# A change to a kernel

A Trainium2 kernel in raw Bass for eight cores. Each change is traced through the code before it is run; then its result is given, and at the end why.

## The inputs

From the reference program:

~~~python
D_MODEL = 2048
BATCH = 4
SEQ = 4096
DEPTH = 1
MEM_LEN = 256
POOL_WIDTH = D_MODEL // 2
POOL_WINDOWS = (2, 4, 8, 16)
POOL_GROUPS = len(POOL_WINDOWS)
POOL_GROUP_DIM = POOL_WIDTH // POOL_GROUPS
SGU_WIDTH = D_MODEL // 2
SGU_CHUNK = 128
SGU_HEADS = 8
SGU_HEAD_DIM = SGU_WIDTH // SGU_HEADS
XATTN_HEADS = 4
XATTN_HEAD_DIM = D_MODEL // 8
XATTN_WIDTH = XATTN_HEADS * XATTN_HEAD_DIM
BRANCH_WIDTHS = (POOL_WIDTH, SGU_WIDTH, XATTN_WIDTH)
MIX_WIDTH = POOL_WIDTH + SGU_WIDTH + XATTN_WIDTH
IN_SPLITS = (POOL_WIDTH, POOL_WIDTH, SGU_WIDTH, SGU_WIDTH, SGU_WIDTH, XATTN_WIDTH, XATTN_WIDTH)
IN_WIDTH = sum(IN_SPLITS)
EPS = 1e-6
kernel_name = "hybrid_pool_sgu_memxattn_layer"
def setup_inputs(seed: int = 0) -> dict:
    key = jax.random.key(seed)
    ks = jax.random.split(key, 16)
    f32 = jnp.float32
    nrm = lambda k, shape, s: jax.random.normal(k, shape, f32) * s
    return {
        "x": nrm(ks[0], (BATCH, SEQ, D_MODEL), 1.0),
        "mem": nrm(ks[1], (BATCH, MEM_LEN, D_MODEL), 1.0),
        "norm_pre": 1.0 + nrm(ks[2], (DEPTH, D_MODEL), 0.05),
        "w_in": nrm(ks[3], (DEPTH, D_MODEL, IN_WIDTH), D_MODEL ** -0.5),
        "pool_w": nrm(ks[4], (DEPTH, POOL_GROUPS, POOL_GROUP_DIM, POOL_GROUP_DIM), POOL_GROUP_DIM ** -0.5),
        "pool_scale": 1.0 + nrm(ks[5], (DEPTH, POOL_WIDTH), 0.1),
        "sgu_ln_g": 1.0 + nrm(ks[6], (DEPTH, SGU_WIDTH), 0.05),
        "sgu_ln_b": nrm(ks[7], (DEPTH, SGU_WIDTH), 0.02),
        "sgu_w": nrm(ks[8], (DEPTH, SGU_HEADS, SGU_CHUNK, SGU_CHUNK), SGU_CHUNK ** -0.5),
        "sgu_b": 1.0 + nrm(ks[9], (DEPTH, SGU_HEADS, SGU_CHUNK), 0.1),
        "mem_norm": 1.0 + nrm(ks[10], (D_MODEL,), 0.05),
        "w_kv": nrm(ks[11], (DEPTH, D_MODEL, 2 * XATTN_WIDTH), D_MODEL ** -0.5),
        "branch_norm": 1.0 + nrm(ks[12], (DEPTH, MIX_WIDTH), 0.05),
        "w_out": nrm(ks[13], (DEPTH, MIX_WIDTH, D_MODEL), MIX_WIDTH ** -0.5),
        "norm_post": 1.0 + nrm(ks[14], (DEPTH, D_MODEL), 0.05),
    }
~~~

## The kernel

This version passes the check below. Parts that the changes do not touch are left out, as marked.

~~~python
import numpy as np
import ml_dtypes
from contextlib import ExitStack
import concourse.bass as bass
import concourse.mybir as mybir
from concourse.bass_utils import run_bass_kernel_spmd
F32 = mybir.dt.float32
BF16 = mybir.dt.bfloat16
AF = mybir.ActivationFunctionType
ALU = mybir.AluOpType
AX = mybir.AxisListType
D = 2048
# ... lines 13 to 45 left out
        before = self.tenant.get(b)
# ... lines 47 to 61 left out
    for br in ("A", "C", "B"):
# ... lines 63 to 78 left out
    for db in range(4):
        for br in range(3):
# ... lines 81 to 115 left out
def build(at):
# ... lines 117 to 306 left out
    def tensor_program(engine):
# ... lines 308 to 510 left out
        def v_half(t, hf, after=None):
# ... lines 512 to 572 left out
        gA, gE, gB, before = {}, {}, {}, []
# ... lines 574 to 617 left out
        def part4(i, tp):
            pe.wait_ge(a_c, ("u2", i, tp))
            prod(i, tp, 7, gA[(i, tp)], False, False)
# ... lines 621 to 633 left out
        for j in range(4):
            i = 2 * j
            for tp in range(2):
# ... lines 637 to 646 left out
                part4(i, tp)
# ... lines 648 to 652 left out
            for tp in range(2):
# ... lines 654 to 658 left out
                part4(i + 1, tp)
# ... lines 660 to 686 left out
        for g in (2, 3):
# ... lines 688 to 696 left out
            part4(i, 0)
# ... lines 698 to 708 left out
            part4(i, 1)
# ... lines 710 to 717 left out
            part4(i + 1, 0)
# ... lines 719 to 724 left out
            part4(i + 1, 1)
            part5(i + 1, 1)
        def scores(hh, tb):
            n = SOFT_AT[(hh, tb)]
            tp, l = divmod(tb, 2)
            i = 12 + 2 * hh
            bs = [seat(("S", n, hb), v_op, ("pn", n, hb)) for hb in range(2)]
            pe.wait_ge(d_kvr[0], 0)
            if l:
                pe.wait_ge(v_c, ("c22", i, tp))
            else:
                pe.wait_ge(v_c, ("c11", i, tp))
                pe.wait_ge(a_c, ("c21", i, tp))
            for hb in range(2):
                for q2 in range(2):
                    q = hb * 2 + q2
                    for dc in range(2):
                        m = mm(psb(bs[hb], q2 * 256, q2 * 256 + 256), lhsT=qd[dc][tb][:, q * 128:(q + 1) * 128],
                               rhs=kT[:, hh * 2 + dc, :], start=dc == 0, stop=dc == 1)
                m.then_inc(*acc.up(("S", n, hb)))
        def pv(hh, tb):
            n = SOFT_AT[(hh, tb)]
            pe.wait_ge(d_kvr[1], 0)
            pe.wait_ge(d_pt[n % 4], n)
            for dc in range(2):
                b = seat(("O", hh, tb, dc), v_tmp, ("ov", hh, tb, dc))
                c0 = hh * 256 + dc * 128
                for mc in range(2):
                    m = mm(psb(b), lhsT=vmem[:, mc, c0:c0 + 128], rhs=pT[n % 4][:, :, mc, :], start=mc == 0, stop=mc == 1)
                m.then_inc(*acc.up(("O", hh, tb, dc)))
            acc.now[("O", hh, tb)] = acc.n
        def c_ss(hh, tb):
            pe.wait_ge(a_stat, ("brs", 2))
            pe.wait_ge(p_sum, ("pc", hh, tb))
            ss(sqp, 1, tb, ("ssC", hh, tb), hh == 3)
        for hh in range(4):
            i = 12 + 2 * hh
            part1(i, 0)
            if hh:
                pv(hh - 1, 3)
                pv(hh - 1, 2)
            part2(i, 0)
            if hh:
                c_ss(hh - 1, 0)
            part3(i, 0)
            if hh == 0:
                w_ss(3, 1)
            part4(i, 0)
            if hh == 0:
                py(3, 3)
                py(3, 2)
            part5(i, 0)
            if hh:
                c_ss(hh - 1, 3)
            else:
                w_ss(3, 0)
            part1(i, 1)
            scores(hh, 1)
            part2(i, 1)
            if hh:
                c_ss(hh - 1, 2)
            part3(i, 1)
            part4(i, 1)
            scores(hh, 0)
            part5(i, 1)
            if hh == 0:
                w_ss(3, 3)
            part1(i + 1, 0)
            if hh == 0:
                w_ss(3, 2)
            scores(hh, 3)
            part2(i + 1, 0)
            part3(i + 1, 0)
            part4(i + 1, 0)
            scores(hh, 2)
            part5(i + 1, 0)
            part1(i + 1, 1)
            if hh < 3:
                pv(hh, 1)
            part2(i + 1, 1)
# ... lines 805 to 820 stand in the diff
            b = seat(("o", half, db, i, br), a_row if br == 0 else (v_row if br == 2 else a_so), (half, db, i, br))
            pe.wait_ge(d_yl[(br, t // 8)], 0)
            if br == 1:
                pe.wait_ge(a_y, (15, t // 4))
            for hf in range(2):
                pe.wait_ge(d_o[s][hf], w)
                for k in range(hf * 4, hf * 4 + 4):
                    m = mm(psb(b), lhsT=yT[:, br * 8 + k, t * 128:(t + 1) * 128], rhs=wo[s][:, k, :], start=k == 0,
                           stop=k == 7)
            m.then_inc(*acc.up(("o", half, db, i, br)))
            acc.now[("wo", w)] = acc.n
        def unit(half, db, i):
            for br in BRO:
                o_mm(half, db, i, br)
        def by_branch(half, db, grp):
# ... lines 836 to 843 stand in the diff
            unit(0, 1, i)
        by_branch(0, 1, [5, 6])
        for br in (0, 2):
            for i in range(7):
                o_mm(0, 2, i, br)
        for db, br in LATE:
            for i in range(2):
                o_mm(0, db, i, br)
        for i in range(2, 6):
            o_mm(0, 2, i, 1)
            for br in BRO:
                o_mm(0, 3, i, br)
        for db, br in LATE:
            o_mm(0, db, 6, br)
        for db in range(2):
            m4 = 4 - 2 * db
            by_branch(1, db, ORDR[:m4])
            for i in ORDR[m4:7]:
                unit(1, db, i)
            by_branch(1, db, ORDR[7:])
        for p, db in LAST_SEQ[:-1]:
            unit(1, db, ORDR[p])
        i = ORDR[8]
        o_mm(1, 3, i, 0)
        o_mm(1, 3, i, 2)
        t, w = tok_of(1, i), WO_AT[(1, 3, 1)]
        s = WO_SLOT[w]
        for h in range(2):
            b = seat(("end", h), a_so, ("end", h))
            for hf in range(2):
                pe.wait_ge(d_o[s][hf], w)
                for k in range(hf * 4, hf * 4 + 4):
                    m = mm(psb(b, 0, 256), lhsT=yT[:, 8 + k, t * 128:(t + 1) * 128], rhs=wo[s][:, k, h * 256:h * 256 + 256],
                           start=k == 0, stop=k == 7)
            m.then_inc(*acc.up(("end", h)))
        _, before = banks.take("tail", None, True)
        banks.now["tail_before"] = (next(n for n, m in marks.items() if m is before[0]), before[1])
    def scalar_program(engine):
        act = Lane(engine)
        fn = engine.activation
        def square(q, src, n, k):
            if q > 1:
                act.wait_ge(acc, ("sum", q - 2))
            if q == 1:
                act.wait_ge(acc, "warm")
            fn(out=sqx[q % 2][:, 0:n].rearrange("p (k t) -> p k t", k=k), in_=src, func=AF.Square).then_inc(
                *a_sq.up(("x", q)))
        def x_square(tb, i):
            act.wait_ge(d_x(tb, i // 2), ("x", tb))
            square(tb * 8 + i, x_v(tb, i // 2)[:, i % 2 * 2:i % 2 * 2 + 2, :], 1024, 2)
        def rstd(bkey, skey, lnkey, n, dst, out):
            act.wait_ge(acc, skey)
            act.wait_ge(v_init, "eps")
            fn(out=dst, in_=psb(banks.of(bkey), 0, n), func=AF.Ln, bias=sc(ST_EPS), scale=1.0 / D).then_inc(
                *a_stat.up(lnkey))
            act.wait_ge(a_stat, lnkey)
            fn(out=dst, in_=dst, func=AF.Exp, scale=-0.5).then_inc(*a_stat.up(out))
        def x_rstd(tb):
            if tb == 2:
                act.wait_ge(v_h, ("n", 0, 15))
            if tb == 3:
                act.wait_ge(v_h, ("n", 1, 15))
            rstd(("ssx", tb), ("sum", tb * 8 + 7), ("ln", tb), 512, rst[tb][:], ("rst", tb))
        def halo_copy(g, cc):
            if g > 1:
                act.wait_ge(v_op, ("dT", g - 2, cc, 3))
            act.wait_ge(acc, ("halo", g, cc))
            engine.copy(out=xa[g % 2][cc][:, 0:16], in_=psb(banks.of(("halo", g, cc)), 0, 16)).then_inc(
                *a_tmp.up(("halo", g, cc)))
        def xa_copy(g, cc, tb):
            if tb:
                act.wait_ge(v_tmp, ("carry", g, cc, tb - 1))
            elif g > 1:
                act.wait_ge(v_op, ("dT", g - 2, cc, 3))
            act.wait_ge(acc, ("A", g, tb, cc))
            engine.copy(out=xa[g % 2][cc][:, 16:528], in_=psb(banks.of(("A", g, tb, cc)))).then_inc(
                *a_tmp.up(("xa", g, cc, tb)))
        y_of = {}
        def silu(bkey, ti, key):
            if ti in y_of:
# ... lines 924 to 1233 left out
        for hh in range(4):
# ... lines 1235 to 1354 left out
        for db in range(2):
# ... lines 1356 to 1361 left out
        for p, db in LAST_SEQ:
# ... lines 1363 to 1376 left out
    def vector_program(engine):
# ... lines 1378 to 1486 left out
                stt(out=tmp[ts + dc][:], in0=psb(banks.of(("py", g, tb, dc))), scalar=cp[:, CP_PSC + ch:CP_PSC + ch + 1],
                    in1=tmp[ts + dc][:], op0=ALU.mult, op1=ALU.mult).then_inc(*v_tmp.up(("mix", g, tb, dc)))
# ... lines 1489 to 1703 left out
        def post(i, tp, w):
            k, d, l = KIND[i], w // 20, int(w in (12, 22))
            tb, g = 2 * tp + l, PAIRS[i][0][1]
            if k == "u":
                if g:
                    dve.wait_ge(a_y, (16 + 2 * (g - 1) + d, tb))
                else:
                    dve.wait_ge(acc, ("v", 15, 1))
            elif k == "x":
                if g == 2:
                    for h in range(5):
                        dve.wait_ge(d_yb[h], 0)
                else:
                    dve.wait_ge(v_op, ("dT", 2, d, 1))
            elif k == "q":
                if g:
                    dve.wait_ge(acc, ("S", SOFT_AT[(g - 1, tb)], 1))
                else:
                    dve.wait_ge(v_op, ("dT", 3, 1, 1))
            elif k in ("ag", "cg"):
                c = (2 if k == "ag" else 4 + 4) * 1
                c = 2 * g + d if k == "ag" else 8 + 2 * g + d
                if tp:
                    dve.wait_ge(a_y, (c, l))
                elif i > 9:
                    dve.wait_ge(a_y, (c - 2, 2 + l))
                else:
                    dve.wait_ge(a_y, (23, 2))
            dve.wait_ge(acc, ({12: "p3", 22: "p7", 11: "p2"}[w], i, tp))
            dve.wait_ge(a_c, ({12: "u2", 22: "s5", 11: "p1"}[w], i, tp))
            src = psb(banks.of(({12: "GE", 22: "GA", 11: "GB"}[w], i, tp)))
            add = {12: tU, 22: tS, 11: tP[i > 11]}[w]
            tt(out=dest(i, tp, w), in0=src, in1=add[:], op=ALU.add).then_inc(*v_c.up((f"c{w}", i, tp)))
# ... lines 1737 to 1772 left out
        for j in range(4):
            i = 2 * j
            for tp in range(2):
# ... lines 1776 to 1778 left out
                post(i, tp, 12)
                u_mult(i, tp, 12)
                post(i, tp, 22)
# ... lines 1782 to 1784 left out
                post(i, tp, 11)
# ... lines 1786 to 1793 left out
            for tp in range(2):
                last21(i - (tp == 0), 1 - tp)
                post(i, tp, 12)
                post(i, tp, 22)
                g_mult(i, tp, 12)
                g_mult(i, tp, 22)
                post(i, tp, 11)
# ... lines 1801 to 1854 left out
                stt(out=G[dc][l][:], in0=psb(banks.of(("py", g, tb, dc))), scalar=cp[:, CP_PSC + ch:CP_PSC + ch + 1],
                    in1=G[dc][l][:], op0=ALU.mult, op1=ALU.mult).then_inc(*v_tmp.up(("mix", g, tb, dc)))
        def posts(i, tp):
            post(i, tp, 12)
            post(i, tp, 22)
            post(i, tp, 11)
            if tp:
                w_sums(i + 1)
        for g in (2, 3):
# ... lines 1864 to 1868 left out
            posts(i, 0)
            if g == 3:
                w_mix(2, 3)
                w_mix(2, 2)
            lev(g, 0, 0)
            posts(i, 1)
            lev(g, 1, 0)
            posts(i + 1, 0)
            lev(g, 0, 1)
            w_mix(g, 1)
            w_mix(g, 0)
            posts(i + 1, 1)
        def soft_a(hh, tb):
            n = SOFT_AT[(hh, tb)]
            k4 = n % 2 * 4
            for hb in range(2):
                c = k4 + hb * 2
                v = psb(banks.of(("S", n, hb))).rearrange("p (h m) -> p h m", h=2)
                dve.wait_ge(acc, ("S", n, hb))
                engine.reduce_max(out=sc(ST_MX + c, 2), in_=v, axis=AX.X).then_inc(*v_stat.up(("mx", n, hb)))
                dve.wait_ge(v_stat, ("mx", n, hb))
                ts_(out=sc(ST_NB + c, 2), in0=sc(ST_MX + c, 2), scalar1=-1.0 / 16, scalar2=None, op0=ALU.mult).then_inc(
                    *v_stat.up(("nb", n, hb)))
        def soft_b(hh, tb):
            n = SOFT_AT[(hh, tb)]
            k4 = n % 2 * 4
            for hb in range(2):
                c = k4 + hb * 2
                v = psb(banks.of(("S", n, hb))).rearrange("p (h m) -> p h m", h=2)
                dve.wait_ge(a_exp, (n, hb))
                engine.reciprocal(out=sc(ST_RI + c, 2), in_=sc(ST_SM + c, 2)).then_inc(*v_stat.up(("ri", n, hb)))
                dve.wait_ge(v_stat, ("ri", n, hb))
                if n > 1:
                    dve.wait_ge(d_pt[(n - 2) % 4], n - 2)
                tt(out=pn[n % 2][:, hb * 2:hb * 2 + 2, :], in0=v, in1=sc(ST_RI + c, 2).unsqueeze(2).to_broadcast([128, 2, 256]),
                   op=ALU.mult).then_inc(*v_op.up(("pn", n, hb)))
        def c_out(hh, tb):
            tp, l = divmod(tb, 2)
            i = 13 + 2 * hh
            for dc in range(2):
                dve.wait_ge(acc, ("O", hh, tb, dc))
                if (dc, l) == (1, 0):
                    dve.wait_ge(a_c, ("c21", i, tp))
                else:
                    dve.wait_ge(a_tmp, (("g12" if l else "g11") if dc == 0 else "g22", i, tp))
                tt(out=G[dc][l][:], in0=psb(banks.of(("O", hh, tb, dc))), in1=G[dc][l][:], op=ALU.mult).then_inc(
                    *v_tmp.up(("ov", hh, tb, dc)))
        for hh in range(4):
            i = 12 + 2 * hh
            if hh:
                c_out(hh - 1, 3)
                c_out(hh - 1, 2)
            else:
                lev(3, 1, 1)
            posts(i, 0)
            if hh == 0:
                w_mix(3, 3)
                w_mix(3, 2)
            if hh == 1:
                branch_recip(0)
                branch_recip(2)
            soft_a(hh, 1)
            post(i, 1, 12)
            post(i, 1, 22)
            soft_b(hh, 1)
            if hh == 0:
                post(i, 1, 11)
            soft_a(hh, 0)
            if hh:
                post(i, 1, 11)
            i += 1
            w_sum(i, "S1")
            w_sum(i, "S2")
            soft_b(hh, 0)
            w_sum(i, "S4")
            w_sum(i, "S3")
            soft_a(hh, 3)
            post(i, 0, 12)
            post(i, 0, 22)
            soft_b(hh, 3)
# ... lines 1949 to 1957 stand in the diff
            c = ST_RBR + br * 16 + tok_of(half, i)
            dve.wait_ge(v_stat, ("rbr", br))
            dve.wait_ge(acc, ("o", half, db, i, br))
            if br == 2:
                dve.wait_ge(a_row, (half, db, i, 0))
            else:
                dve.wait_ge(v_row, (half, db, i, 2))
            ra = row_ap(i, db)
            stt(out=ra, in0=asrow(i, psb(banks.of(("o", half, db, i, br)))), scalar=sc(c), in1=ra, op0=ALU.mult,
                op1=ALU.add).then_inc(*v_row.up((half, db, i, br)))
        def row_scale(half, i):
            t = tok_of(half, i)
            dve.wait_ge(a_so, (half, 3, i, 1))
            engine.reduce_sum(out=sc(ST_FO + t), in_=sc(ST_SO + t * 4, 4), axis=AX.X).then_inc(*v_stat.up(("fo", t)))
            dve.wait_ge(a_stat, ("fr", t))
            engine.reciprocal(out=sc(ST_FR + t), in_=sc(ST_FR + t)).then_inc(*v_stat.up(("fr", t)))
            dve.wait_ge(v_stat, ("fr", t))
            dve.wait_ge(d_gp, 0)
            rf = row_full(i)
            stt(out=rf, in0=rf, scalar=sc(ST_FR + t), in1=asrow(i, gpost[:]), op0=ALU.mult, op1=ALU.mult).then_inc(
                *v_row.up(("final", half, i)))
        waiting = []
        def quarters(n):
            for _ in range(min(n, len(waiting))):
                i, db = waiting.pop(0)
                t, j = tok_of(1, i), XROW[i]
                end = i == ORDR[8] and db == 3
                dve.wait_ge(v_stat, ("fr", t))
                if j == 10:
                    dve.wait_ge(d_xq[db], 0)
                else:
                    dve.wait_ge(d_xr[j], 0)
                if end:
                    dve.wait_ge(v_row, "tail")
                else:
                    dve.wait_ge(p_row, (db, i))
                src = psb(banks.of("tail")) if end else rows[i][:, db, :]
                stt(out=asrow(j, rows[i][:, db, :]), in0=asrow(j, src), scalar=sc(ST_FR + t), in1=row_ap(j, db),
                    op0=ALU.mult, op1=ALU.add).then_inc(*v_row.up(("x", i, db)))
        def unit(half, db, i):
            row(half, db, i, 2)
            quarters(1)
            row(half, db, i, 1)
        def by_branch(half, db, grp):
            if (half, db) == (0, 0):
                branch_recip(1)
            for br in (2, 1):
                for i in grp:
                    row(half, db, i, br)
        by_branch(0, 0, list(range(7)))
        by_branch(0, 1, [0, 1])
        for i in range(2, 5):
            unit(0, 1, i)
        by_branch(0, 1, [5, 6])
        for i in range(7):
            row(0, 2, i, 2)
        for i in range(2):
            row(0, 2, i, 1)
        for br in (2, 1):
            for i in range(2):
                row(0, 3, i, br)
        row_scale(0, 0)
        for i in range(2, 6):
            row(0, 2, i, 1)
            if i < 4:
                row_scale(0, i - 1)
            row(0, 3, i, 2)
            row(0, 3, i, 1)
        row(0, 2, 6, 1)
        row_scale(0, 3)
        row_scale(0, 4)
        row(0, 3, 6, 2)
        row_scale(0, 5)
        row(0, 3, 6, 1)
        row_scale(0, 6)
        for db in range(2):
            m4 = 4 - 2 * db
            by_branch(1, db, ORDR[:m4])
            for i in ORDR[m4:7]:
                unit(1, db, i)
            by_branch(1, db, ORDR[7:])
        pend = []
        for p, db in LAST_SEQ:
# ... lines 2041 to 2236 left out
        for hh in range(4):
# ... lines 2238 to 2299 left out
        for db in range(2):
# ... lines 2301 to 2309 left out
        for p, db in LAST_SEQ:
# ... lines 2311 to 2401 left out
        for hh in range(4):
# ... lines 2403 to 2438 left out
        for db in range(4):
# ... lines 2440 to 2453 left out
        for p, db in LAST_SEQ:
# ... lines 2455 to 2509 left out
    for db in range(4):
        for br in range(3):
# ... lines 2512 to 2537 left out
        b, half = c // 2, c % 2
# ... lines 2539 to 2554 left out
        b, half = c // 2, c % 2
        out[b, half * TC:(half + 1) * TC] = res.results[c]["out"]
    return out
~~~

## The check

Each version is built for the chip and then run in the instruction-level simulator with its race detector on. The run must end, and the outputs must be finite and agree with the reference within bounds. A version can fail by a data race, a semaphore race, a deadlock, NaN or inf, wrong values, a read of memory that it has not written, or a refusal by the build. The simulator fills memory that was never written with NaN and refuses most reads of bytes that still belong to an earlier tile.

## Change 1, to the kernel above

~~~diff
--- before.py
+++ after.py
@@ -805,16 +805,17 @@
             if hh < 3:
                 pv(hh, 0)
             part3(i + 1, 1)
+            part4(i + 1, 1)
             if hh == 3:
                 pv(hh, 1)
                 pv(hh, 0)
-            part4(i + 1, 1)
             part5(i + 1, 1)
-            c_ss(hh, 1)
+            if hh < 3:
+                c_ss(hh, 1)
         close()
+        c_ss(3, 1)
         pv(3, 3)
         pv(3, 2)
-        c_ss(3, 0)
         def o_mm(half, db, i, br):
             t, w = tok_of(half, i), WO_AT[(half, db, br)]
             s = WO_SLOT[w]
@@ -836,8 +837,8 @@
             for br in BRO:
                 for i in grp:
                     o_mm(half, db, i, br)
-                    if (half, db, br) == (0, 0, 0) and i in (2, 4):
-                        c_ss(3, 3 if i == 2 else 2)
+                    if (half, db, br) == (0, 0, 0) and i in (0, 2, 4):
+                        c_ss(3, {0: 0, 2: 3, 4: 2}[i])
         by_branch(0, 0, list(range(7)))
         by_branch(0, 1, [0, 1])
         for i in range(2, 5):
@@ -1949,9 +1950,17 @@
             post(i, 0, 11)
             soft_a(hh, 2)
             soft_b(hh, 2)
-            c_out(hh, 1)
-            c_out(hh, 0)
-            posts(i, 1)
+            if hh < 3:
+                c_out(hh, 1)
+                c_out(hh, 0)
+            else:
+                post(i, 1, 12)
+                post(i, 1, 22)
+                c_out(hh, 1)
+                c_out(hh, 0)
+                post(i, 1, 11)
+            if hh < 3:
+                posts(i, 1)
         c_out(3, 3)
         c_out(3, 2)
         def row(half, db, i, br):
~~~

### Trace

1. The diff, hunk by hunk.
   - PE, end of the `hh` loop: for `hh == 3`, `part4(19, 1)` moves ahead of `pv(3, 1)` and `pv(3, 0)`. For `hh < 3` those two calls already sit earlier, so the order is unchanged there. It touches the product's PSUM bank `gA`, the "O" banks, and waits on `a_c` and `d_pt`.
   - PE, same place: `c_ss(3, 1)` leaves the loop and comes after `close()`, ahead of `pv(3, 3)`. `c_ss(3, 0)` leaves that spot.
   - PE, `by_branch`: `c_ss(3, 0)` is issued after `o_mm(0, 0, 0, 0)`, beside the existing calls at `i` 2 and 4. It touches the ssC accumulation and the counter `acc`.
   - VectorE, end of the `hh` loop: for `hh == 3`, the order becomes `post(19,1,12)`, `post(19,1,22)`, `c_out(3,1)`, `c_out(3,0)`, `post(19,1,11)`. The call `posts(19,1)` goes, and with it `w_sums(20)`. It touches `G[dc][l]`, the banks GE, GA, GB and O, and the counters `v_c` and `v_tmp`.

2. PE, `part4` ahead of `pv`. `part4` begins with `pe.wait_ge(a_c, ("u2", i, tp))`, here ("u2", 19, 1), and issues product 7. `pv(3, 1)` then waits on `d_kvr[1]` and `d_pt[n % 4]`, and its seat waits on the old tenant of its bank. Could PE stall on u2 while ScalarE waits for something that needs `pv(3, 1)`? ScalarE's order between u2 of (19, 1) and the C outputs of tb 1 is in left-out lines, so this stays undecided.

3. PE, the moved sums. `c_ss` waits `a_stat` ("brs", 2) and `p_sum` ("pc", hh, tb). The latter needs the branch C product of (3, tb), which depends on `c_out(3, tb)`.
   - `c_ss(3, 1)` now precedes `pv(3, 3)`. Neither `c_out(3, 1)` nor `c_out(3, 0)` uses the result of `pv(3, 3)`; they wait on ("O", 3, 1, dc) and ("O", 3, 0, dc), which PE has issued earlier in both cases.
   - `c_ss(3, 0)` follows `o_mm(0, 0, 0, 0)`, and the reciprocal of branch 1, `branch_recip(1)`, is called on VectorE at the start of its `by_branch(0, 0, ...)`. The first VectorE reads there are br 2 rows, whose `o_mm` calls follow the br 0 ones if `BRO` starts with 0; the existing `c_ss` calls at 2 and 4 have the same placement, so one more earlier in the br 0 list comes before them.
   - The moved matmuls still pass `hh == 3` as the last argument of `ss`, each for its own `tb`.

4. VectorE, `w_sums(20)` dropped. The explicit calls in this loop are `w_sum(13 + 2*hh, ...)`, and the products of this loop are 12 to 19 (`i = 12 + 2 * hh`, plus 1). A product 20 appears in no printed call, so nothing printed reads what `w_sums(20)` would give. Its body is left out.

5. VectorE, waits of the moved posts. With `hh = 3` the loop has `i = 18`, then `i += 1` gives 19. In `post(i, tp, w)` with (19, 1, 12): `d = 12 // 20 = 0`, and `l = int(w in (12, 22)) = 1`.

   Which `k` applies? `c_out` uses `i = 13 + 2 * hh`, which is 19 for hh 3, and waits for `a_tmp` "g12", "g11", "g22" and `a_c` "c21" of that `i`, before multiplying `G[dc][l]` by the "O" bank. So product 19 is the gate of head 3 in branch C, the "cg" case, with g = 3; the table `KIND` itself is left out. The even product is the query: `scores` takes its `qd` operand after "c22", "c11", "c21" of `12 + 2 * hh`.

   For "cg", `c = 2 * g + d if k == "ag" else 8 + 2 * g + d`, so c = 14. Then `if tp: dve.wait_ge(a_y, (c, l))` gives a wait for `a_y` (14, 1). For w = 22, d = 1 and c = 15, so the wait is `a_y` (15, 1). For w = 11, l = 0 and d = 0, so it is `a_y` (14, 0).

6. What does `a_y` (14, 1) stand for? `o_mm` with `br == 1` reads `yT[:, 8 + k, ...]` after `pe.wait_ge(a_y, (15, t // 4))`; so `a_y` (c, tb) is ScalarE's completion of channel block c of the mix for token block tb, and blocks 8 to 15 are branch C. Block 14 is head 3, dc 0; token block 1 is tp 0, l 1.
   The arithmetic of the other arms fits: for tp 0 of a later gate, the wait is `a_y` (c - 2, 2 + l), the previous head's block at tb 2 or 3. That is the release of `G[d][l]` before the next value is written there. The buffer has no tp index: `c_out(hh, tb)` uses `l` from `divmod(tb, 2)` and writes `G[dc][l]` for tb 1 and tb 3 alike.

7. Could block (14, 1) be finished before `c_out(3, 1)` runs? Branch C's value for tb 1, dc 0 is formed in `c_out(3, 1)`: `tt(out=G[dc][l][:], in0=psb(banks.of(("O", hh, tb, dc))), in1=G[dc][l][:], op=ALU.mult).then_inc(*v_tmp.up(("ov", hh, tb, dc)))`. Its result, marked ("ov", 3, 1, 0), is the gated attention output. The finished block 14 of `yT` at tb 1 has no other printed source for head 3's attention. ScalarE's own instruction is in a left-out part, yet it needs that product to have the right value, so its increment of `a_y` (14, 1) comes after ("ov", 3, 1, 0).

8. The two orders on VectorE.
   - Before: `c_out(3,1)` marks ("ov", 3, 1, 0) and ("ov", 3, 1, 1); `c_out(3,0)` marks tb 0; then `post(19,1,12)` waits `a_y` (14, 1), which ScalarE can deliver.
   - After: `post(19,1,12)` comes first and waits `a_y` (14, 1). VectorE's queue is a strict FIFO in the Trainium skill's account of PSUM, so `c_out(3,1)` behind it does not start. ScalarE's block 14 at tb 1 needs ("ov", 3, 1, 0) from that `c_out`. Neither side moves.
   For a middle trip, hh = 1, the branch `if hh < 3` keeps `c_out(1,1)`, `c_out(1,0)`, `posts(15,1)`, so products 13, 15 and 17 are unaffected. Only the last trip closes the ring.

9. Is there some other way past the wait? An earlier tick of `a_y` would have to cover the key (14, 1); earlier ticks belong to other blocks, and `wait_ge` asks for this key's own count. If ScalarE did mark the key without waiting for "ov", then `post(19,1,12)` would write the tp 1 gate over the tp 0 gate in `G[0][1]` before `c_out(3,1)` reads it. That would be a failure too, but one that requires the passing version's ScalarE to finish block 14 without its attention factor.

10. The rest of the VectorE hunk. `post(19,1,22)` would stall in the same manner on `a_y` (15, 1), which needs ("ov", 3, 1, 1). `post(19,1,11)` after both `c_out` calls waits `a_y` (14, 0), after ("ov", 3, 0, 0); that order is sound. All operands keep their engines and memories, and no new buffer is named.

11. Weighing. The certain fault is the ring in step 8: VectorE at `post(19,1,12)` waits for ScalarE's block (14, 1), and that block waits for `c_out(3,1)`, queued behind it on VectorE. No timing breaks it. The possible PE ring of step 2 is of the same kind. The moved sums look sound. The remaining doubt is the left-out ScalarE code and the `KIND` table. The forecast is a deadlock.

Verdict before the run: it deadlocks (chance of passing: 4 in 100).

### Result

The version deadlocked.

~~~text
DeadlockException: Deadlock detected!
simulate(): machine quiescent with 5 timeline(s) still parked — deadlock:
  Core 0: ACT waits for DVE, DVE waits for ACT.
  Core 0: ACT is stuck at I-8038 (EventSemaphore, just before kernel.py:1125): dve_tmp (Sem112) is 163 and must be >= 164. DVE I-10116 (TensorTensor, kernel.py:1915) would add 1, but comes 9 instructions after I-10107, where DVE is stuck; 7 more instructions would add to it.
  Core 0: DVE is stuck at I-10107 (EventSemaphore, just before kernel.py:1737): act_y (Sem105) is 88 and must be >= 89. ACT I-8041 (Activation, kernel.py:1130) would add 1, but comes 3 instructions after I-8038, where ACT is stuck; 7 more instructions would add to it.
  Core 0: PL is stuck at I-10933 (EventSemaphore, just before kernel.py:2173): act_y (Sem105) is 88 and must be >= 90. ACT I-8041 (Activation, kernel.py:1130) would add 1, but comes 3 instructions after I-8038, where ACT is stuck; 7 more instructions would add to it.
  Core 0: PE is stuck at I-5067 (EventSemaphore, just before kernel.py:593): dve_post (Sem119) is 181 and must be >= 183. DVE I-10110 (TensorTensor, kernel.py:1737) would add 1, but comes 3 instructions after I-10107, where DVE is stuck; 2 more instructions would add to it.
  Core 0: SP is stuck at I-11278 (EventSemaphore, just before kernel.py:2407): acc_done (Sem100) is 787 and must be >= 788. PE I-5075 (Matmult, kernel.py:593) would add 1, but comes 8 instructions after I-5067, where PE is stuck; 201 more instructions would add to it.
~~~

## Trying a fix

Step 8 found this ring. DVE at I-10107 lacks act_y 89, key (14, 1), and ACT at I-8038 lacks dve_tmp 164 from c_out's I-10116. Only `c_out(3, 1)` must precede the two posts; `c_out(3, 0)` may stay behind them, since they write only `G[0][1]` and `G[1][1]`.

~~~diff
--- before.py
+++ after.py
@@ -1955,7 +1955,7 @@
                 c_out(hh, 0)
             else:
+                c_out(hh, 1)
                 post(i, 1, 12)
                 post(i, 1, 22)
-                c_out(hh, 1)
                 c_out(hh, 0)
                 post(i, 1, 11)
~~~

PE's missing 183 on dve_post is the count of `post(19, 1, 22)`, so PE likely stands in the final `close()`, past both `pv` calls; `c_out(3, 1)` can run, then ACT, then the posts. The new risk is ScalarE's left-out order: "s5" or block (15, 1) might lie behind ("ov", 3, 0, 0). PL's target of 90 suggests that both blocks of token block 1 come together. The moved sums could still hide a second fault. A pass is likelier than not. Chance of passing: 80 in 100.

The patched version passed the check.

The run shows that it is enough for `c_out(3, 1)` alone to go first, and that the PE moves and the dropped `w_sums(20)` pass with it; it was not run on a chip. The patch cures the ring. It gives up only the two posts' lead over `c_out(3, 1)`. That the posts write only `G[0][1]` and `G[1][1]` was a guess at the left-out `dest`, and PE's place in `close()` and ScalarE's order were guesses too.

## Why change 1 failed

An in-order engine must not wait for a count that depends on its own later work. `post` takes that wait from `dve.wait_ge(a_y, (c, l))`, and `c_out(3, 1)` supplies the value that ScalarE has to consume first. Before the change both `c_out` calls stood ahead of `posts(i, 1)` in each trip, so the increment preceded the wait.

The wait appears to be needed, though `dest` is left out: `G[dc][l]` has no tp index.

A chip would hang too (not run): the cycle is in the program's own semaphore waits, and the Trainium skill names an unsatisfiable set of waits as a cause of hangs.

The trace in hindsight. The forecast was right. Steps 5 to 8 decided it, and they hold.

Steps 6 and 7 inferred ScalarE's side from left-out lines, and step 5 took "cg" without the printed `KIND`; the ACT and DVE lines of the message bear them out. Step 2 left a PE ring undecided: the patched version keeps that PE order and passes, so there is none. Step 4's dropped `w_sums(20)` rested on an unseen body; the patched version still leaves the call out and passes the check. The moved sums of step 3 pass in it as well.

To carry over. When a call is moved ahead of other work on one in-order engine, as here the producer of a buffer's next value ahead of the operation on its present value, follow each wait of the moved call to its increment and check that the increment does not depend on work now queued behind that wait.
